# A change to a kernel

A Trainium2 kernel in raw Bass. Each change is traced through the code before it is run; then its result is given, and at the end why.

## The inputs

From the reference program:

~~~python
D_MODEL = 1024
BATCH = 1
SEQ = 1024
DEPTH = 1
POOL_WINDOWS = (2, 4, 8, 16)
N_POOL_GROUPS = len(POOL_WINDOWS)
POOL_WIDTH = D_MODEL
POOL_GROUP = POOL_WIDTH // N_POOL_GROUPS
HEAD_DIM = 64
N_Q_HEADS = D_MODEL // HEAD_DIM
N_KV_HEADS = 2
GQA_GROUP = N_Q_HEADS // N_KV_HEADS
WINDOW = 128
BLOCK = 128
ROPE_DIM = HEAD_DIM // 4
ROPE_THETA = 500000.0
Q_WIDTH = N_Q_HEADS * HEAD_DIM
KV_WIDTH = N_KV_HEADS * HEAD_DIM
D_FF = 2816
CONV_WIDTH = 3
EPS = 1e-6
IN_WIDTH = POOL_WIDTH + Q_WIDTH + 2 * KV_WIDTH + 2 * D_MODEL
DEPTH_2 = 2
CTX_LEN = 256
GRID_W = 64
Q_BLOCK = 128
ROPE_THETA_2 = 10000.0
NORM_EPS = 1e-6
N_MIXERS = 2
GQA_HEADS = 16
GQA_KV_HEADS = 4
GQA_GROUP_2 = GQA_HEADS // GQA_KV_HEADS
GQA_HEAD_DIM = 64
GQA_WIDTH = GQA_HEADS * GQA_HEAD_DIM
GQA_KV_WIDTH = GQA_KV_HEADS * GQA_HEAD_DIM
GQA_IN_COLS = 2 * GQA_KV_WIDTH + 2 * GQA_WIDTH
GQA_CTX_COLS = 2 * GQA_KV_WIDTH
MLA_HEADS = 16
MLA_NOPE = 64
MLA_ROPE = 32
MLA_V = 64
MLA_Q_LORA = 384
def setup_inputs(seed=0):
    out = dict(first_inputs(seed))
    for name, value in second_inputs(seed + 1).items():
        if name != "x":
            out[name + "_2"] = value
    return out
def setup_inputs(seed=0):
    import zlib
    import numpy as np
    out = dict(_drawn_inputs(seed))
    spreads = {}
    factors = {'b_gate': 2.956,
     'q_norm': 8.0,
     'k_norm': 8.0,
     'sinks': 8.0,
     'conv_b': 4.179,
     'ctx_2': 8.0,
     'c_ctx_2': 4.734,
     'l0_b_mod_2': 8.0,
     'l0_norm_2': 8.0,
     'l0_q_norm_2': 8.0,
     'l0_k_norm_2': 8.0,
     'l1_b_mod_2': 8.0,
     'l1_norm_2': 8.0,
     'l1_kv_a_norm_2': 8.0,
     'l1_q_a_norm_2': 8.0,
     'l1_w_q_b_2': 5.495,
     'l1_q_norm_2': 8.0,
     'l1_k_nope_norm_2': 8.0,
     'l1_k_rope_norm_2': 8.0}
    for name, (base, spread) in spreads.items():
        noise = np.random.default_rng([zlib.crc32(name.encode()), seed]).standard_normal(out[name].shape)
        drawn = base * np.exp(spread * noise) if base else spread * noise
        out[name] = __import__('jax').numpy.asarray(drawn.astype(out[name].dtype))
    for name, factor in factors.items():
        out[name] = (out[name] * factor).astype(out[name].dtype)
    return out
~~~

## The kernel

This version passes the check below. Parts that the changes do not touch are left out, as marked.

~~~python
from contextlib import ExitStack
import numpy as np
import concourse.bass as bass
from concourse import mybir
F32 = mybir.dt.float32
R32 = mybir.dt.float32r
I32 = mybir.dt.int32
ALU = mybir.AluOpType
ACT = mybir.ActivationFunctionType
AX = mybir.AxisListType
P = 128
D = 1024
KT = D // P
S = 1024
CTX = 256
N = S + CTX
C = 512
# ... lines 18 to 21 left out
WINDOWS = (2, 4, 8, 16)
PAD = 16
MASKED = -1e30
LN_EXP = "natural_log_exp_and_others"
CHUNKS_X = [(0, C), (C, C)]
CHUNKS_ALL = [(0, C), (C, C), (S, CTX)]
FFN_GROUPS = [(0, 6), (6, 6), (12, 6), (18, 4)]
VEC_PARTS = [
# ... lines 30 to 32 left out
    ("l1_kn_gain", 1), ("l1_kr_gain", 1), ("inv_freq", 1), ("sin_sign", 1),
# ... lines 34 to 36 left out
for _name, _w in VEC_PARTS:
    VEC_AT[_name] = _n
    _n += _w
NVEC = _n
# ... lines 41 to 48 stand in the diff
for _g, (_f0, _nf) in enumerate(FFN_GROUPS):
    PLAN.append((f"up{_g}", "w_up", 2 * _f0, 2 * _nf, 1024, 2))
    PLAN.append((f"down{_g}", "w_down" if _nf == 6 else "w_down_last", 8 * _g if _nf == 6 else 0, 8, _nf * P, 2))
# ... lines 52 to 60 left out
        self.name, self.array, self.first, self.panels, self.cols, upp = spec
        self.units_of = {"kv": [2, 8], "l0_v": [10, 0]}.get(self.name) or [upp] * self.panels
        self.upp = upp
        self.p0, self.u0 = p0, u0
# ... lines 65 to 71 left out
STREAM = {s.name: s for s in STREAMS}
# ... lines 73 to 75 left out
SPLIT_CREDIT = 2
EVAC_CREDIT = 4
def mixed_program(nc, A, out):
    ctx = ExitStack()
    with ctx:
        def sem(name):
            return ctx.enter_context(nc.semaphore(name))
        def dram(name, shape):
            return nc.dram_tensor(name, shape, F32, kind="Internal").ap()
        class Scope:
            def __init__(self):
                self.stack = ExitStack()
            def sb(self, name, shape, dt=F32, side="left"):
                return self.stack.enter_context(nc.sbuf_tensor(name, shape, dt, side=side))
            def close(self):
                self.stack.close()
        base = Scope()
        w_stage = [base.sb(f"w_stage{s}", [P, 1024]) for s in range(2)]
        w_hi = [base.sb(f"w_hi{s}", [P, 1024], R32) for s in range(2)]
        w_lo = [base.sb(f"w_lo{s}", [P, 1024], R32) for s in range(2)]
# ... lines 96 to 103 left out
        PB = [ctx.enter_context(nc.psum_tensor(f"PB{b}", [P, C], F32)) for b in range(3)]
        PMX = ctx.enter_context(nc.psum_tensor("PMX", [P, 3 * C], F32))
        PD = [ctx.enter_context(nc.psum_tensor(f"PD{b}", [P, C], F32)) for b in range(2)]
        BANK = [PB[0][:, :], PB[1][:, :], PB[2][:, :], PMX[:, 0:C]]
        SIDE = [PD[0][:, :], PD[1][:, :]]
        def vec(name, k=0, rows=P):
            at = VEC_AT[name] + k
            return VEC[0:rows, at:at + 1]
# ... lines 112 to 116 left out
        w_loaded = [sem(f"w_loaded{s}") for s in range(2)]
        w_hi_done = sem("w_hi_done")
        w_split = sem("w_split")
        units_done = sem("units_done")
        unit_evac = sem("unit_evac")
        phase_end, pe_phase_end = sem("phase_end"), sem("pe_phase_end")
        vec_loaded = sem("vec_loaded")
        x_loaded = [sem(f"x_loaded{h}") for h in range(2)]
        ended = {}
        def end_phase(eng, name, wait=True):
            k = ended[name] = ended.get(name, 0) + 1
            eng.drain().then_inc(pe_phase_end if name == "pe" else phase_end, 1)
            if wait:
                wait_phase(eng, k, name != "pe")
        def wait_phase(eng, k, on_pe=True):
# ... lines 132 to 140 stand in the diff
            return A[st.array][st.first + idx, :, :]
        def load_next(sp, st, i, last):
            for s in range(2):
                nxt, idx = (st.next, s) if last else (st, i * 2 + 2 + s)
                if nxt is None:
                    return
                sp.wait_ge(w_split, idx + (SPLIT_CREDIT + nxt.p0 - 1))
                sp.dma_start(w_stage[s][:, 0:nxt.cols], panel_src(nxt, idx)).then_inc(w_loaded[s], 16)
        def split_panel(pool, st, s, pair, used, idx):
            pool.wait_ge(w_loaded[s], pair * 16 + 16)
            if used is not None:
                pool.wait_ge(units_done, used)
            z = zero[:, 0:1].to_broadcast([P, st.cols])
            pool.tensor_tensor(w_hi[s][:, 0:st.cols], w_stage[s][:, 0:st.cols], z, ALU.add).then_inc(w_hi_done, 1)
            pool.wait_ge(w_hi_done, idx + (st.p0 + 1))
            pool.tensor_tensor(w_lo[s][:, 0:st.cols], w_stage[s][:, 0:st.cols],
                               w_hi[s][:, 0:st.cols].bitcast(F32), ALU.subtract).then_inc(w_split, 1)
        def split_stream(pool, st):
            def body(i, last):
                for s in range(2):
                    if not last:
                        split_panel(pool, st, s, i + (st.p0 // 2 + 1), i * (2 * st.upp) + (st.u0 + (s + 1) * st.upp),
                                    i * 2 + 2 + s)
                    elif st.next is not None:
                        done = st.u0 + sum(st.units_of[:st.panels - 1 + s])
                        split_panel(pool, st.next, s, st.next.p0 // 2, done, s)
            pairs(pool, st.panels // 2, body)
        def ring_sp(sp, st, beside=None):
            def body(i, last):
                if beside is not None:
                    beside(i)
                load_next(sp, st, i, last)
            pairs(sp, st.panels // 2, body)
        def split3(pe, ps, wh, wl, xh, xl, first, last):
            pe.matmul(ps, wh, xh, start=first, stop=False)
            pe.matmul(ps, wh, xl, start=False, stop=False)
# ... lines 177 to 200 stand in the diff
            with dve.Fori(0, st.panels // 2) as i:
                for u in range(U):
                    s, c = divmod(u, len(chunks))
                    o, n = chunks[c]
                    dve.wait_ge(units_done, i * U + (st.u0 + u + 1))
                    x = X[:, bass.ds(i * 2 + s, 1), o:o + n].rearrange("p o n -> p (o n)")
                    ps = BANK[u % banks][:, 0:n]
                    if gate is None:
                        dve.tensor_tensor(x, ps, x, ALU.add).then_inc(unit_evac, 1)
                    else:
                        dve.scalar_tensor_tensor(out=x, in0=ps, scalar=gate(i * 2 + s, c), in1=x, op0=ALU.mult,
                                                 op1=ALU.add).then_inc(unit_evac, 1)
# ... lines 213 to 216 left out
        const_ready = sem("const_ready")
# ... lines 218 to 273 left out
        class Norm:
# ... lines 275 to 285 left out
            def act(self, act, loaded=None):
                kt = self.kt
# ... lines 288 to 326 left out
            def ready(self, pe):
                return lambda c, k: pe.wait_ge(self.lo, self.j0 + c * self.kt + k + 1)
            def dve(self, dve):
                for ci, (o, n) in enumerate(self.chunks):
                    dve.wait_ge(self.rs, 2 * (self.c0 + ci) + 2)
                    def low(k):
                        j = ci * self.kt + k
                        dve.wait_ge(self.hi, self.j0 + j + 1)
                        dve.scalar_tensor_tensor(out=self.HL[:, k, o:o + n], in0=self.T[j % 2][:, 0:n],
                                                 scalar=self.shift(k, ci), in1=self.HH[:, k, o:o + n].bitcast(F32),
                                                 op0=ALU.add, op1=ALU.subtract).then_inc(self.lo, 1)
                    for k in range(self.kt):
# ... lines 339 to 341 left out
                        dve.scalar_tensor_tensor(out=self.T[j % 2][:, 0:n], in0=self.src[:, self.first + k, o:o + n],
                                                 scalar=self.gain(k, ci), in1=self.RS[ci % 2][:, 0:n],
                                                 op0=ALU.mult, op1=ALU.mult).then_inc(self.t, 1)
                        if k:
                            low(k - 1)
                    low(self.kt - 1)
        mix1 = Scope()
        MIX = mix1.sb("MIX", [P, KT, S])
# ... lines 350 to 363 stand in the diff
        pool_win = sem("pool_window")
        pool_res = sem("pool_result")
        pool_hi, pool_lo = sem("pool_hi_done"), sem("pool_lo_done")
# ... lines 367 to 413 stand in the diff
            dve.wait_ge(pool_pad, 3)
            dve.wait_ge(corr_loaded, 16)
# ... lines 416 to 423 stand in the diff
                    lo += step
                    dve.tensor_tensor(dst[:, lo:], src[:, lo:], src[:, lo - step:PAD + S - step], ALU.add)\
                       .then_inc(pool_win, 1)
# ... lines 427 to 429 left out
                dve.tensor_tensor(src[:, PAD:2 * PAD], src[:, PAD:2 * PAD], CORR[:, g * PAD:(g + 1) * PAD], ALU.mult)\
                   .then_inc(pool_win, 1)
                w_count += 1
                dve.wait_ge(pool_win, w_count)
                res = SB if src is SA else SA
# ... lines 435 to 441 stand in the diff
            def __init__(self, name, scope):
                def two(what, dt=F32):
                    return [scope.sb(f"{name}_{what}{b}", [P, C], dt) for b in range(2)]
                self.ZG, self.SQ, self.RS = two("zg"), two("sq"), two("rs")
                self.QH, self.QL = two("qh", R32), two("ql", R32)
                self.ZS, self.T1 = scope.sb(f"{name}_zs", [P, C]), scope.sb(f"{name}_t1", [P, C])
        head_sems = [sem(f"heads_{x}") for x in ("squares", "mean", "rsqrt", "link", "split", "stored0", "stored1")]
        heads_before = [0, 0]
        class Heads:
            def __init__(self, units, bufs, rows, dim, gain, sums, tables, mask):
# ... lines 452 to 454 left out
                (self.sq, self.mean, self.rs, self.link, self.split, *self.stored) = head_sems
# ... lines 456 to 469 left out
            def dve_finish(self, dve, evac, j, b, o, n, pair):
# ... lines 471 to 473 left out
                def link(ins):
                    step[0] += 1
                    ins.then_inc(self.link, 1)
                    dve.wait_ge(self.link, j * self.links + (self.l0 + step[0]))
# ... lines 478 to 507 left out
        def body_units(st, chunks, per_panel=1):
            return [(s, m, c, o, n) for s in range(2) for m in range(per_panel) for c, (o, n) in enumerate(chunks)]
        def lagged(eng, st, U, begin, finish, finish_first=False):
            begin(0, 0)
            def body(i, last):
                for u in range(1, U + 1):
                    if finish_first:
                        finish(i, u - 1)
                    if u < U or not last:
                        begin(i + u // U, u % U)
                    if not finish_first:
                        finish(i, u - 1)
            pairs(eng, st.panels // 2, body)
        def heads_act(act, hd, st, chunks, banks, per_panel=1):
# ... lines 522 to 529 left out
        def heads_dve(dve, hd, st, chunks, per_panel=1):
# ... lines 531 to 533 left out
            def body(i, last):
                for u in range(U):
                    hd.dve_finish(dve, i * U + (EVAC_CREDIT + st.u0 + u + 1), i * U + u, u % 2, units[u][3], units[u][4],
                                  i * (U // 2) + u // 2)
            pairs(dve, st.panels // 2, body)
        def heads_pe(pe, hd, st, chunks, banks, HH, HL, kt=KT, per_panel=1, width=P, ready=None):
            units = body_units(st, chunks, per_panel)
            U = len(units)
            def products(i, u):
# ... lines 543 to 546 left out
                ps = BANK[u % banks][0:width, 0:n]
                for k in range(kt):
# ... lines 549 to 551 left out
                    mm = split3(pe, ps, w_hi[s][:, at:at + width], w_lo[s][:, at:at + width],
# ... lines 553 to 555 left out
        def heads_sp(sp, hd, st, chunks, stores, per_panel=1):
            units = body_units(st, chunks, per_panel)
            U = len(units)
            def body(i, last):
                load_next(sp, st, i, last)
                for u, (s, m, c, o, n) in enumerate(units):
                    rows, hi, lo = stores(i, s, m, o, n)
                    hd.sp_store(sp, i * U + u, u % 2, hi, lo, rows, n)
# ... lines 564 to 567 left out
        class Values:
# ... lines 569 to 575 left out
            def pe(self, pe, st, first, panels, tiles, u_first, HH, HL, kt, banks):
                for j, (s, t) in enumerate(self.units(tiles, panels)):
# ... lines 578 to 581 left out
                    ps = BANK[(u_first + j) % banks][:, 0:self.width]
                    for k in range(kt):
                        w = slice(k * self.width, (k + 1) * self.width)
                        tok = slice(t * P, (t + 1) * P)
                        mm = split3(pe, ps, HH[:, k, tok], HL[:, k, tok], w_hi[slot][:, w], w_lo[slot][:, w],
                                    k == 0, k == kt - 1)
                    mm.then_inc(units_done, 1)
            def act(self, act, st, panels, tiles, u_first, banks):
                for j, _ in enumerate(self.units(tiles, panels)):
                    act.wait_ge(units_done, st.u0 + u_first + j + 1)
                    if j >= 2:
                        act.wait_ge(self.stored[j % 2], 32 * (j // 2))
                    act.activation(self.VH[j % 2][:, :], BANK[(u_first + j) % banks][:, 0:self.width], ACT.Copy).then_inc(self.hi, 1)
            def dve(self, dve, st, panels, tiles, u_first, banks):
                for j, _ in enumerate(self.units(tiles, panels)):
                    dve.wait_ge(self.hi, j + 1)
                    dve.tensor_tensor(self.VL[j % 2][:, :], BANK[(u_first + j) % banks][:, 0:self.width],
                                      self.VH[j % 2][:, :].bitcast(F32), ALU.subtract).then_inc(unit_evac, 1)
            def sp(self, sp, st, panels, tiles, u_first):
                for j, (s, t) in enumerate(self.units(tiles, panels)):
                    sp.wait_ge(unit_evac, EVAC_CREDIT + st.u0 + u_first + j + 1)
                    for d, v in ((vh_d, self.VH), (vl_d, self.VL)):
                        sp.dma_start(d[t, :, s * self.width:(s + 1) * self.width], v[j % 2][:, :].bitcast(F32))\
                          .then_inc(self.stored[j % 2], 16)
# ... lines 606 to 619 stand in the diff
        heads_q1 = Heads(16, hb1, P, 64, vec("q_gain"), blocks[:, :], (COS1, SIN1), MASK1)
        heads_k1 = Heads(2, hb1, P, 64, vec("k_gain"), blocks[:, :], (COS1, SIN1), MASK1)
        values1 = Values("v1", q1, P)
        q1.close()
        rope1.close()
        def rope1_sp(sp):
            sp.dma_start(POS_I[:, :], A["positions"][0, :].partition_broadcast(P)).then_inc(pos_loaded, 16)
        def rope1_dve(dve):
            count = [0]
            def link(ins):
                count[0] += 1
                ins.then_inc(rope_link, 1)
                dve.wait_ge(rope_link, count[0])
            magic = 1.5 * 2.0 ** 23
            two_pi = 2.0 * np.pi
            c1 = 6.28125
            c2 = float(np.float32(np.round((two_pi - c1) * 2.0 ** 20) / 2.0 ** 20))
            c3 = float(np.float32(two_pi - c1 - c2))
            dve.wait_ge(pos_loaded, 16)
            link(dve.tensor_copy(ANG[:, :], POS_I[:, :]))
            link(dve.tensor_scalar(ANG[:, :], ANG[:, :], vec("inv_freq"), None, ALU.mult))
            link(dve.tensor_scalar(TURN[:, :], ANG[:, :], 1.0 / two_pi, magic, ALU.mult, ALU.add))
            link(dve.tensor_scalar(TURN[:, :], TURN[:, :], magic, None, ALU.subtract))
            for c in (c1, c2, c3):
                link(dve.scalar_tensor_tensor(out=ANG[:, :], in0=TURN[:, :], scalar=-c, in1=ANG[:, :],
                                              op0=ALU.mult, op1=ALU.add))
            pi = float(np.nextafter(np.float32(np.pi), np.float32(0)))
            link(dve.tensor_scalar(COS1[:, :], ANG[:, :], two_pi / 4, None, ALU.add))
            link(dve.tensor_scalar(TURN[:, :], COS1[:, :], pi, -two_pi, ALU.is_gt, ALU.mult))
# ... lines 649 to 656 stand in the diff
            act.activation(SIN1[:, :], ANG[:, :], ACT.Sin).then_inc(rope_sin, 1)
        def rows_of(d, first, count, o, n):
            return d[bass.ds(first, count), o:o + n]
        def q1_sp(sp):
            heads_sp(sp, heads_q1, STREAM["q"], CHUNKS_X,
                     lambda i, s, m, o, n: (slice(0, P), rows_of(qh_d, i * 256 + s * P, P, o, n),
                                            rows_of(ql_d, i * 256 + s * P, P, o, n)))
        def kv1_sp(sp):
            st = STREAM["kv"]
# ... lines 666 to 671 left out
        def kv1_pe(pe):
            st = STREAM["kv"]
            pe.wait_ge(w_split, SPLIT_CREDIT + st.p0 + 1)
            for c, (o, n) in enumerate(CHUNKS_X):
                unit_begin(pe, st.u0 + c, 4)
                for k in range(KT):
                    w = slice(k * P, (k + 1) * P)
                    mm = split3(pe, BANK[c], w_hi[0][:, w], w_lo[0][:, w], HH[:, k, o:o + n], HL[:, k, o:o + n],
# ... lines 680 to 699 left out
        B = P
# ... lines 701 to 729 left out
        X = base.sb("X", [P, KT, N], side="right")
# ... lines 731 to 740 left out
        def gate_parts(K):
            g, k = divmod(K, HALF)
            res = []
# ... lines 744 to 808 left out
        def swa_pe(pe):
            def gate(m, k0, k1):
# ... lines 811 to 815 left out
                for k in range(k0, k1):
                    w = slice(k * P, (k + 1) * P)
                    mm = split3(pe, gate_ps[m % 2], w_hi[slot][:, w], w_lo[slot][:, w], HH[:, k, tok], HL[:, k, tok],
# ... lines 819 to 821 left out
            def maxima(K):
# ... lines 823 to 831 left out
                for h in range(2):
                    mx = swa_MX.rearrange("p (h s) -> p h s", h=2)[:, h, 0:m]
                    pe.matmul(mx, swa_Q1[q][:, h, t * B:(t + 1) * B], swa_K1[:, lo_:lo_ + m], start=True, stop=False)
                    mm = pe.matmul(mx, ident[:, :], swa_MQ[:, 2 * B - m:], start=False, stop=True)
# ... lines 836 to 853 left out
            def values(K):
# ... lines 855 to 860 left out
                for x, (kt_, b, at) in enumerate(parts):
                    ph, pl = swa_PH[b % 4][:, :, at:at + B], swa_PL[b % 4][:, :, at:at + B]
                    pe.matmul(o, swa_V1[:, kt_, :], ph, start=(x == 0), stop=False)
                    pe.matmul(o, swa_V1[:, kt_, :], pl, start=False, stop=False)
                    mm = pe.matmul(o, swa_V2[:, kt_, :], ph, start=False, stop=(x == len(parts) - 1))
# ... lines 866 to 872 stand in the diff
            for g in range(2):
                K0 = g * HALF
                if g:
# ... lines 876 to 971 left out
        def swa_pool(pool):
            def panel_hi(j):
                pool.wait_ge(w_loaded[j % 2], (GATES.p0 + j) // 2 * 16 + 16)
                pool.wait_ge(units_done, GATES.u0 + 2 * j - 2)
                pool.tensor_tensor(w_hi[j % 2][:, :], w_stage[j % 2][:, :], zero[:, 0:1].to_broadcast([P, 1024]), ALU.add)\
                    .then_inc(w_hi_done, 1)
            def panel_lo(j):
                pool.wait_ge(w_hi_done, GATES.p0 + j + 1)
                pool.tensor_tensor(w_lo[j % 2][:, :], w_stage[j % 2][:, :], w_hi[j % 2][:, :].bitcast(F32),
                                   ALU.subtract).then_inc(w_split, 1)
            AFTER = {0: 4, 6: 5, 11: 6, 16: 7, 22: 8, 27: 9, 32: 11, 35: 12, 40: 13, 46: 14, 51: 15, 56: 16, 62: 17}
# ... lines 983 to 989 stand in the diff
                    panel_hi(10)
                    panel_lo(10)
                pool.wait_ge(a1["hi"], K + 1)
                pool.tensor_tensor(swa_PL[K % 4][:, :, 0:m], swa_PF[K % 2][:, :, 0:m],
                                   swa_PH[K % 4][:, :, 0:m].bitcast(F32), ALU.subtract).then_inc(a1["lo"], 1)
# ... lines 995 to 998 left out
        def swa_dve(dve):
# ... lines 1000 to 1003 left out
            dve.tensor_scalar(swa_NS[:, :], VEC[:, at:at + HEADS], -8.0, None, ALU.mult).then_inc(a1["const"], 1)
# ... lines 1005 to 1130 left out
        FH = ffn.sb("ffn_hi", [P, KT, S], R32)
        FL = ffn.sb("ffn_lo", [P, KT, S], R32)
        n2 = Scope()
        norm2 = Norm("norm2", n2, CHUNKS_X, lambda k, c: vec("ffn_norm", k), lambda k, c: zero[:, :], FH, FL, X)
# ... lines 1135 to 1140 left out
        conv_pad, conv_step, silu_done, hidden = sem("conv_pad"), sem("conv_step"), sem("silu_done"), sem("hidden")
        CR_CONV, CR_HID = 6, 3
        ffn.close()
        mods.close()
        def mods_beside(dve, m0):
            def beside(i, u):
# ... lines 1147 to 1155 left out
        def out_dve(dve):
# ... lines 1157 to 1159 left out
            add_residual(dve, STREAM["out"], CHUNKS_X, 4, beside=mods_beside(dve, 0))
        def ffn_sp(sp):
            for g in range(len(FFN_GROUPS)):
                ring_sp(sp, STREAM[f"up{g}"])
# ... lines 1164 to 1187 stand in the diff
            dve.sem_inc(conv_step, CR_CONV)
            dve.sem_inc(hidden, CR_HID)
            for g, (f0, nf) in enumerate(FFN_GROUPS):
                st = STREAM[f"up{g}"]
                with dve.Fori(0, nf) as i:
                    for s in range(2):
                        dve.wait_ge(unit_evac, i * 4 + (EVAC_CREDIT + st.u0 + 2 * s + 2))
                        dve.wait_ge(hidden, i * 3 + (3 * f0 + CR_HID))
# ... lines 1196 to 1199 left out
                        dve.tensor_scalar(y, CU[s][:, 2:2 + S], w(2), VEC[:, bass.ds(i + (VEC_AT["conv_b"] + col), 1)],
                                          ALU.mult, ALU.add).then_inc(conv_step, 1)
                        for j in (1, 0):
                            dve.wait_ge(conv_step, i * 6 + (6 * f0 + CR_CONV + 3 * s + 2 - j))
                            dve.scalar_tensor_tensor(out=y, in0=CU[s][:, j:j + S], scalar=w(j), in1=y,
                                                     op0=ALU.mult, op1=ALU.add).then_inc(conv_step, 1)
                    dve.wait_ge(conv_step, i * 6 + (6 * f0 + CR_CONV + 6))
# ... lines 1207 to 1215 left out
        class SiluGates:
# ... lines 1217 to 1233 left out
            def sp(self, sp):
                def body(i, last):
                    load_next(sp, self.st, i, last)
                    for u in range(self.U):
                        s, c = divmod(u, len(self.chunks))
                        o, n = self.chunks[c]
                        sp.wait_ge(unit_evac, i * self.U + (EVAC_CREDIT + self.st.u0 + u + 1))
                        sp.dma_start(gate_d[bass.ds(i * 2 + s, 1), :, o:o + n].rearrange("o p n -> (o p) n"),
                                     self.G[u][:, 0:n]).then_inc(self.stored[u], 16)
# ... lines 1243 to 1251 left out
        class Attention:
# ... lines 1253 to 1295 left out
            def tasks(self, k, last):
                q, kk = divmod(k, self.SB // 2)
                res, n_tile, n_group = [], 0, 0
# ... lines 1299 to 1306 left out
            def run(self, eng, step, finish):
                for k in range(self.LAG):
                    step(0, k, False)
                def body(i, last):
                    for k in range(self.LAG, self.SB + self.LAG):
                        if k < self.SB or not last:
                            step(i + k // self.SB, k % self.SB, last)
                        finish(i, k - self.LAG)
                pairs(eng, HEADS // 2, body)
            def wait_lo(self, eng, i, k):
# ... lines 1317 to 1319 left out
                count = sum(1 for x in range(k + 1) if self.dve_lo(x) == mine)
# ... lines 1321 to 1339 left out
            def sp(self, sp):
# ... lines 1341 to 1347 left out
                def body(i, last):
                    sp.wait_ge(self.pv, i * self.SB + CR_PV2)
                    self.load_kv(sp, 1, kv_row(i, 1))
                    self.load_q(sp, 1, i * 2 + 1)
                    sp.wait_ge(self.fin, i * (2 * self.NC) + CR_FIN2)
                    sp.dma_start(self.G[:, :], gate_d[bass.ds(i, 1), :, 0:self.nq].rearrange("o p n -> (o p) n"))\
                      .then_inc(self.gate_loaded, 16)
                    if not last:
                        sp.wait_ge(self.pv, i * self.SB + (CR_PV2 + self.SB // 2))
                        self.load_kv(sp, 0, kv_row(i + 1, 0))
                        self.load_q(sp, 0, i * 2 + 2)
                pairs(sp, HEADS // 2, body)
            def pe(self, pe):
# ... lines 1361 to 1364 left out
                SB, NC = self.SB, self.NC
                mr = self.dim if self.mla else P
                def maxima(i, q, c, t, tile, first_of_head, head):
# ... lines 1368 to 1371 left out
                    kt = self.keys[c]
                    lo_, hi_ = kt[0] * P, (kt[-1] + 1) * P
                    for s in range(lo_, hi_, C):
                        e = min(s + C, hi_)
                        mm = pe.matmul(PMX[:, s - lo_:e - lo_], self.Q[q][0][0:mr, o:o + P], self.K[q][0][0:mr, s:e],
# ... lines 1377 to 1384 left out
                def scores(i, k):
                    q, c, t, first, _ = self.steps[k]
# ... lines 1387 to 1392 left out
                    K, Q = self.K[q], self.Q[q]
                    if self.mla:
                        pe.matmul(s, K[0][0:97, keys], Q[0][0:97, o:o + n], start=True, stop=False)
                        pe.matmul(s, K[0][0:96, keys], Q[1][:, o:o + n], start=False, stop=False)
                        mm = pe.matmul(s, K[1][:, keys], Q[0][0:96, o:o + n], start=False, stop=True)
                    else:
                        pe.matmul(s, K[0][:, keys], Q[0][:, o:o + n], start=True, stop=False)
                        mm = pe.matmul(s, K[1][:, keys], Q[1][:, o:o + n], start=False, stop=True)
                    mm.then_inc(self.scores, 1)
                def values(i, k):
                    q, c, t, first, last_ = self.steps[k]
# ... lines 1404 to 1423 left out
            def act(self, act):
# ... lines 1425 to 1427 left out
                SB, NC = self.SB, self.NC
# ... lines 1429 to 1464 left out
            def pool(self, pool):
                pool.sem_inc(self.lo_pool, self.n_pool)
                def body(i, last):
                    for k in range(self.SB):
                        if not self.dve_lo(k):
                            self.low(pool, i, k)
                pairs(pool, HEADS // 2, body)
            def dve(self, dve):
                SB, NC, R = self.SB, self.NC, 2 * self.NT
# ... lines 1474 to 1525 left out
        LH = lay0.sb("l0_hi", [P, KT, N], R32)
        LL = lay0.sb("l0_lo", [P, KT, N], R32)
# ... lines 1528 to 1565 left out
        NT = N // P
# ... lines 1567 to 1569 left out
        def l0v_pe(pe):
# ... lines 1571 to 1573 left out
            for t in range(NT):
                unit_begin(pe, st.u0 + t, 4)
                tok = slice(t * P, (t + 1) * P)
                for k in range(KT):
                    w = slice(k % 4 * 256, k % 4 * 256 + 256)
                    mm = split3(pe, BANK[t % 4][:, 0:256], LH[:, k, tok], LL[:, k, tok], w_hi[k // 4][:, w],
# ... lines 1580 to 1597 left out
        def l0out_sp(sp):
            st = STREAM["l0_out"]
            conds_sp(sp, cond_s0)
            def body(i, last):
                mods_sp(sp, i * 2 + 16, mod_w0)
                load_next(sp, st, i, last)
                mods_sp(sp, i * 2 + 17, mod_w0)
# ... lines 1605 to 1608 left out
        def l0out_dve(dve):
            split_l0.dve(dve)
            dve.wait_ge(cond_ready, 4)
            def beside(i, u):
# ... lines 1613 to 1670 left out
        def rotate_kr(dve):
            r = slice(64, 96)
            y, z, h = KRY[r, :], KRS[r, :], KRH[r, 0, :]
            count = [0]
            def link(ins):
                count[0] += 1
                ins.then_inc(kr_link, 1)
                dve.wait_ge(kr_link, count[0])
# ... lines 1679 to 1735 left out
        out_stored = sem("out_stored")
        def l1_gate(n, c):
            return MOD[:, :, 0:1][:, bass.ds(n + 40, 1), :].rearrange("p o n -> p (o n)")
        def store_out(sp):
            st = STREAM["l1_out"]
            def body(i, last):
                load_next(sp, st, i, last)
                for u in range(4):
                    s, c = divmod(u, 2)
                    sp.wait_ge(unit_evac, i * 4 + (EVAC_CREDIT + st.u0 + u + 1))
                    sp.dma_start(out[bass.ds(i * 2 + s, 1), :, c * C:(c + 1) * C].rearrange("o p n -> (o p) n"),
                                 X[:, bass.ds(i * 2 + s, 1), c * C:(c + 1) * C].rearrange("p o n -> p (o n)"))\
                      .then_inc(out_stored, 16)
            pairs(sp, st.panels // 2, body)
            sp.wait_ge(out_stored, 16 * 16)
        block = ctx.enter_context(nc.Block())
# ... lines 1752 to 1764 stand in the diff
            kv1_sp(sp)
            end_phase(sp, "sp")
            swa_sp(sp)
# ... lines 1768 to 1802 left out
            end_phase(sp, "sp")
            store_out(sp)
        @block.scalar
# ... lines 1806 to 1815 stand in the diff
            kv1_act(act)
            end_phase(act, "act")
            swa_act(act)
# ... lines 1819 to 1821 left out
            norm2.act(act)
# ... lines 1823 to 1858 left out
            end_phase(act, "act")
            split_l1.act(act)
        @block.vector
# ... lines 1862 to 1872 stand in the diff
            kv1_dve(dve)
            end_phase(dve, "dve")
            swa_dve(dve)
# ... lines 1876 to 1878 left out
            norm2.dve(dve)
# ... lines 1880 to 1915 left out
            add_residual(dve, STREAM["l1_out"], CHUNKS_X, 4, gate=l1_gate)
        @block.tensor
        def _(pe):
            end_phase(pe, "pe")
# ... lines 1920 to 1926 stand in the diff
            kv1_pe(pe)
            end_phase(pe, "pe", wait=False)
            swa_pe(pe)
            end_phase(pe, "pe")
            split1.pe(pe, STREAM["out"], CHUNKS_X, 4)
            end_phase(pe, "pe")
            norm2.pe(pe)
            end_phase(pe, "pe", wait=False)
# ... lines 1935 to 1937 left out
            end_phase(pe, "pe", wait=False)
            l0q_pe(pe)
            end_phase(pe, "pe", wait=False)
            l0k_pe(pe)
            end_phase(pe, "pe", wait=False)
            l0v_pe(pe)
            end_phase(pe, "pe", wait=False)
# ... lines 1945 to 1953 left out
            end_phase(pe, "pe", wait=False)
            gates1.pe(pe, EH, EL)
            end_phase(pe, "pe", wait=False)
            norm_kv.pe(pe)
            end_phase(pe, "pe", wait=False)
            norm_qa.pe(pe)
            end_phase(pe, "pe", wait=False)
            norm_kr.pe(pe)
            end_phase(pe, "pe", wait=False)
            l1kn_pe(pe)
            end_phase(pe, "pe", wait=False)
            l1v_pe(pe)
            end_phase(pe, "pe", wait=False)
            l1q_pe(pe)
            end_phase(pe, "pe")
            mla.pe(pe)
            end_phase(pe, "pe")
            split_l1.pe(pe, STREAM["l1_out"], CHUNKS_X, 4)
# ... lines 1972 to 1988 stand in the diff
def _panels(w, width, kt=None):
    k, m = w.shape
    return np.ascontiguousarray(w.reshape(k // P, P, m // width, width).transpose(2, 1, 0, 3)).reshape(m // width, P, -1)
# ... lines 1992 to 2100 left out
~~~

## The check

Each version is built for the chip and then run in the instruction-level simulator with its race detector on. The run must end, and the outputs must be finite and agree with the reference within bounds. A version can fail by a data race, a semaphore race, a deadlock, NaN or inf, wrong values, a read of memory that it has not written, or a refusal by the build. The simulator fills memory that was never written with NaN and refuses most reads of bytes that still belong to an earlier tile.

## Change 1, to the kernel above

~~~diff
--- before.py
+++ after.py
@@ -41,8 +41,7 @@
 CONST_AT = {"ident": 0, "ones": 128, "blocks": 256, "mask_t": 384, "mask_q": 384 + 512, "corr": 384 + 512 + 256}
 NCONST = 384 + 512 + 256 + 64
 PLAN = [
-    ("u_a", "w_u", 0, 4, 1024, 2), ("pool_a", "w_pool", 0, 2, 512, 4),
-    ("u_b", "w_u", 4, 4, 1024, 2), ("pool_b", "w_pool", 2, 2, 512, 4),
+    ("u", "w_u", 0, 8, 1024, 2), ("pool", "w_pool", 0, 4, 512, 4),
     ("q", "w_q", 0, 8, 1024, 2), ("kv", "w_kv", 0, 2, 1024, None),
     ("gates", "w_go", 0, 16, 1024, 2), ("out", "w_go", 16, 8, 1024, 2),
 ]
@@ -132,9 +131,11 @@
             eng.wait_ge(phase_end, 3 * k)
             if on_pe:
                 eng.wait_ge(pe_phase_end, k)
-        def pairs(eng, count, body):
-            if count > 1:
-                with eng.Fori(0, count - 1) as i:
+        def pairs(eng, count, body, peel=False):
+            if peel:
+                body(0, False)
+            if count > 1 + peel:
+                with eng.Fori(int(peel), count - 1) as i:
                     body(i, False)
             body(count - 1, True)
         def panel_src(st, idx):
@@ -177,24 +178,51 @@
             return pe.matmul(ps, wl, xh, start=False, stop=last)
         def unit_begin(pe, n, bank_lag):
             pe.wait_ge(unit_evac, n + (EVAC_CREDIT + 1 - bank_lag))
-        def project(pe, st, chunks, HH, HL, banks, kt=KT, ready=None, beside=None):
+        def project(pe, st, chunks, HH, HL, banks, kt=KT, ready=None, beside=None, first=None):
+            def product(s, c, k, bank):
+                o, n = chunks[c]
+                w = slice(k * P, (k + 1) * P)
+                return split3(pe, BANK[bank][:, 0:n], w_hi[s][:, w], w_lo[s][:, w], HH[:, k, o:o + n], HL[:, k, o:o + n],
+                              k == 0, k == kt - 1)
+            def together():
+                for s in range(2):
+                    pe.wait_ge(w_split, SPLIT_CREDIT + st.p0 + s + 1)
+                pe.wait_ge(unit_evac, EVAC_CREDIT + st.u0)
+                for c in range(len(chunks)):
+                    for k in range(kt):
+                        ready(c, k)
+                        mms = [product(s, c, k, s * len(chunks) + c) for s in range(2)]
+                    for mm in mms:
+                        mm.then_inc(units_done, 1)
+            def last_k_after():
+                for s in range(2):
+                    pe.wait_ge(w_split, SPLIT_CREDIT + st.p0 + s + 1)
+                    for c in range(2):
+                        unit_begin(pe, st.u0 + 2 * s + c, 4)
+                        for k in range(kt - 1):
+                            if s == 0 and c == 0:
+                                ready(c, k)
+                            product(s, c, k, 2 * s + c)
+                ready(0, kt - 1)
+                for u in range(4):
+                    product(u // 2, u % 2, kt - 1, u).then_inc(units_done, 1)
             def body(i, last):
+                if first is not None and isinstance(i, int) and i == 0:
+                    {"together": together, "last_k_after": last_k_after}[first]()
+                    return
                 for s in range(2):
                     pe.wait_ge(w_split, i * 2 + (SPLIT_CREDIT + st.p0 + s + 1))
                     for c, (o, n) in enumerate(chunks):
                         u = s * len(chunks) + c
                         unit_begin(pe, i * st.upp * 2 + (st.u0 + u), banks)
-                        ps = BANK[u % banks][:, 0:n]
                         for k in range(kt):
                             if ready is not None and s == 0:
                                 ready(c, k)
-                            w = slice(k * P, (k + 1) * P)
-                            mm = split3(pe, ps, w_hi[s][:, w], w_lo[s][:, w], HH[:, k, o:o + n], HL[:, k, o:o + n],
-                                        k == 0, k == kt - 1)
+                            mm = product(s, c, k, u % banks)
                         mm.then_inc(units_done, 1)
                 if beside is not None:
                     beside(i)
-            pairs(pe, st.panels // 2, body)
+            pairs(pe, st.panels // 2, body, peel=first is not None)
         def add_residual(dve, st, chunks, banks, gate=None, beside=None):
             U = 2 * len(chunks)
             dve.wait_ge(unit_evac, EVAC_CREDIT + st.u0)
@@ -350,14 +378,20 @@
         h1 = Scope()
         HH = h1.sb("h1_hi", [P, KT, S], R32, "right")
         HL = h1.sb("h1_lo", [P, KT, S], R32, "right")
+        rope1 = Scope()
+        COS1 = rope1.sb("cos1", [P, S])
+        SIN1 = rope1.sb("sin1", [P, S])
         n1 = Scope()
+        POS_I = n1.sb("pos_i", [P, S], I32)
+        ANG, TURN = n1.sb("ang", [P, S]), n1.sb("turn", [P, S])
+        pos_loaded, rope_link, rope_sin = sem("pos_loaded"), sem("rope_link"), sem("rope_sin")
         X0 = n1.sb("X0", [P, KT, S])
         norm1 = Norm("norm1", n1, CHUNKS_X, lambda k, c: vec("attn_norm", k), lambda k, c: zero[:, :], HH, HL, X0)
         n1.close()
         pool_scope = Scope()
         UP, SA, SB = [pool_scope.sb(f"pool_{x}", [P, PAD + S]) for x in ("u", "sa", "sb")]
-        POOLH = pool_scope.sb("pool_hi", [P, 4, S], R32)
-        POOLL = pool_scope.sb("pool_lo", [P, 4, S], R32)
+        POOLH = pool_scope.sb("pool_hi", [P, KT, S], R32)
+        POOLL = pool_scope.sb("pool_lo", [P, KT, S], R32)
         CORR = pool_scope.sb("pool_corr", [P, 4 * PAD])
         corr_loaded = sem("corr_loaded")
         pool_pad = sem("pool_pad")
@@ -367,47 +401,46 @@
         pool_scope.close()
         def pool_sp(sp):
             sp.dma_start(CORR[:, :], A["const"][:, CONST_AT["corr"]:CONST_AT["corr"] + 4 * PAD]).then_inc(corr_loaded, 16)
-            for name in ("u_a", "pool_a", "u_b", "pool_b"):
+            for name in ("u", "pool"):
                 ring_sp(sp, STREAM[name])
         def pool_pe(pe):
-            for half in range(2):
-                st = STREAM["u_" + "ab"[half]]
-                project(pe, st, CHUNKS_X, HH, HL, 4, ready=norm1.ready(pe) if half == 0 else None)
-                st = STREAM["pool_" + "ab"[half]]
-                pe.wait_ge(pool_lo, 4 * half + 4)
-                for s in range(2):
-                    pe.wait_ge(w_split, SPLIT_CREDIT + st.p0 + s + 1)
-                    for m in range(2):
-                        for c, (o, n) in enumerate(CHUNKS_X):
-                            u = s * 4 + m * 2 + c
-                            unit_begin(pe, st.u0 + u, 4)
-                            for k in range(2):
-                                w = slice(k * 256 + m * P, k * 256 + m * P + P)
-                                mm = split3(pe, BANK[u % 4], w_hi[s][:, w], w_lo[s][:, w],
-                                            POOLH[:, 2 * s + k, o:o + n], POOLL[:, 2 * s + k, o:o + n], k == 0, k == 1)
-                            mm.then_inc(units_done, 1)
+            project(pe, STREAM["u"], CHUNKS_X, HH, HL, 4, ready=norm1.ready(pe), first="together")
+            st = STREAM["pool"]
+            for g in range(4):
+                s = g % 2
+                pe.wait_ge(w_split, SPLIT_CREDIT + st.p0 + g + 1)
+                pe.wait_ge(pool_lo, 2 * g + 2)
+                for m in range(2):
+                    for c, (o, n) in enumerate(CHUNKS_X):
+                        u = g * 4 + m * 2 + c
+                        unit_begin(pe, st.u0 + u, 4)
+                        for k in range(2):
+                            w = slice(k * 256 + m * P, k * 256 + m * P + P)
+                            mm = split3(pe, BANK[u % 4], w_hi[s][:, w], w_lo[s][:, w],
+                                        POOLH[:, 2 * g + k, o:o + n], POOLL[:, 2 * g + k, o:o + n], k == 0, k == 1)
+                        mm.then_inc(units_done, 1)
         def pool_act(act):
-            for half in range(2):
-                st = STREAM["u_" + "ab"[half]]
-                for t in range(4):
-                    j = half * 4 + t
-                    if j:
-                        act.wait_ge(pool_res, j)
-                    for c in range(2):
-                        act.wait_ge(units_done, st.u0 + 2 * t + c + 1)
-                        act.activation(UP[:, PAD + c * C:PAD + c * C + C], BANK[(2 * t + c) % 4], ACT.Copy)\
-                           .then_inc(unit_evac, 1)
-                    act.wait_ge(pool_res, j + 1)
-                    if half:
-                        act.wait_ge(units_done, STREAM["pool_a"].u0 + 8)
-                    act.activation(POOLH[:, t, :], (SB if WINDOWS[j // 2] in (2, 8) else SA)[:, PAD:], ACT.Copy)\
-                       .then_inc(pool_hi, 1)
-                st = STREAM["pool_" + "ab"[half]]
-                for u in range(8):
-                    act.wait_ge(units_done, st.u0 + u + 1)
-                    tile = half * 4 + u // 2
-                    act.activation(MIX[:, tile, (u % 2) * C:(u % 2) * C + C], BANK[u % 4], ACT.Copy,
-                                   scale=vec("pool_scale", tile)).then_inc(unit_evac, 1)
+            st, sp_ = STREAM["u"], STREAM["pool"]
+            def mixed(u):
+                act.wait_ge(units_done, sp_.u0 + u + 1)
+                tile = u // 2
+                act.activation(MIX[:, tile, (u % 2) * C:(u % 2) * C + C], BANK[u % 4], ACT.Copy,
+                               scale=vec("pool_scale", tile)).then_inc(unit_evac, 1)
+            for j in range(8):
+                if j:
+                    act.wait_ge(pool_res, j)
+                for c in range(2):
+                    u = 2 * j + c
+                    act.wait_ge(units_done, st.u0 + ((1, 3, 2, 4)[u] if u < 4 else u + 1))
+                    act.activation(UP[:, PAD + c * C:PAD + c * C + C], BANK[u % 4], ACT.Copy).then_inc(unit_evac, 1)
+                if j == 7:
+                    for u in range(4):
+                        mixed(u)
+                act.wait_ge(pool_res, j + 1)
+                act.activation(POOLH[:, j, :], (SB if WINDOWS[j // 2] in (2, 8) else SA)[:, PAD:], ACT.Copy)\
+                   .then_inc(pool_hi, 1)
+            for u in range(4, 16):
+                mixed(u)
         def pool_dve(dve):
             for t in (UP, SA, SB):
                 dve.memset(t[:, 0:PAD], 0.0).then_inc(pool_pad, 1)
@@ -416,8 +449,7 @@
             w_count = 0
             for j in range(8):
                 g = j // 2
-                u0 = STREAM["u_" + "ab"[j // 4]].u0 + 2 * (j % 4) + 2
-                dve.wait_ge(unit_evac, EVAC_CREDIT + u0)
+                dve.wait_ge(unit_evac, EVAC_CREDIT + STREAM["u"].u0 + 2 * j + 2)
                 src, dst, other, lo = UP, SA, SB, 0
                 for d in range(g + 1):
                     step = 1 << d
@@ -435,7 +467,7 @@
                 dve.scalar_tensor_tensor(out=res[:, PAD:], in0=src[:, PAD:], scalar=1.0 / WINDOWS[g], in1=UP[:, PAD:],
                                          op0=ALU.mult, op1=ALU.subtract).then_inc(pool_res, 1)
                 dve.wait_ge(pool_hi, j + 1)
-                dve.tensor_tensor(POOLL[:, j % 4, :], res[:, PAD:], POOLH[:, j % 4, :].bitcast(F32), ALU.subtract)\
+                dve.tensor_tensor(POOLL[:, j, :], res[:, PAD:], POOLH[:, j, :].bitcast(F32), ALU.subtract)\
                    .then_inc(pool_lo, 1)
                 dve.wait_ge(pool_lo, j + 1)
         class HeadBuffers:
@@ -606,14 +638,6 @@
                 n = tiles * panels
                 for b in range(2):
                     sp.wait_ge(self.stored[b], 32 * ((n + 1 - b) // 2))
-        rope1 = Scope()
-        COS1 = rope1.sb("cos1", [P, S])
-        SIN1 = rope1.sb("sin1", [P, S])
-        rope_tmp = Scope()
-        POS_I = rope_tmp.sb("pos_i", [P, S], I32)
-        ANG, TURN = rope_tmp.sb("ang", [P, S]), rope_tmp.sb("turn", [P, S])
-        pos_loaded, rope_link, rope_sin = sem("pos_loaded"), sem("rope_link"), sem("rope_sin")
-        rope_tmp.close()
         q1 = Scope()
         hb1 = HeadBuffers("heads1", q1)
         MASK1 = [(r + 8 if r % 16 < 8 else r - 8) for r in range(32)]
@@ -649,8 +673,10 @@
             link(dve.tensor_tensor(COS1[:, :], COS1[:, :], TURN[:, :], ALU.add))
             link(dve.tensor_scalar(COS1[:, :], COS1[:, :], pi, -pi, ALU.min, ALU.max))
             link(dve.tensor_scalar(ANG[:, :], ANG[:, :], pi, -pi, ALU.min, ALU.max))
+        def rope1_sign(dve):
             dve.wait_ge(rope_sin, 2)
-            link(dve.tensor_scalar(SIN1[:, :], SIN1[:, :], vec("sin_sign"), None, ALU.mult))
+            dve.tensor_scalar(SIN1[:, :], SIN1[:, :], vec("sin_sign"), None, ALU.mult).then_inc(rope_link, 1)
+            dve.wait_ge(rope_link, 13)
         def rope1_act(act):
             act.wait_ge(rope_link, 12)
             act.activation(COS1[:, :], COS1[:, :], ACT.Sin).then_inc(rope_sin, 1)
@@ -866,7 +892,7 @@
                 mm.then_inc(a1["pv"], 1)
             for m in range(2):
                 gate(m, 0, KT)
-            wait_phase(pe, 6)
+            wait_phase(pe, 5)
             gate(2, 0, KT)
             gate(3, 0, KT)
             pe.wait_ge(a1["const"], 6)
@@ -983,7 +1009,7 @@
             for j in (2, 3):
                 panel_hi(j)
                 panel_lo(j)
-            wait_phase(pool, 6)
+            wait_phase(pool, 5)
             for K in range(STEPS):
                 m = 2 * B if K % 8 < 7 else B
                 if K == HALF:
@@ -1164,24 +1190,29 @@
                 ring_sp(sp, STREAM[f"down{g}"], (lambda i: mods_sp(sp, i + (4 * g + 4), mod_w)) if g < MODS_IN else None)
         def ffn_pe(pe):
             for g, (f0, nf) in enumerate(FFN_GROUPS):
-                project(pe, STREAM[f"up{g}"], CHUNKS_X, FH, FL, 4, ready=norm2.ready(pe) if g == 0 else None)
+                project(pe, STREAM[f"up{g}"], CHUNKS_X, FH, FL, 4, ready=norm2.ready(pe) if g == 0 else None,
+                        first="together" if g == 0 else None)
                 project(pe, STREAM[f"down{g}"], CHUNKS_X, HIDH, HIDL, 4, kt=nf,
-                        ready=lambda c, k: pe.wait_ge(hidden, CR_HID + 3 * (f0 + k + 1)))
+                        ready=lambda c, k: pe.wait_ge(hidden, CR_HID + 3 * (f0 + k + 1)), first="last_k_after")
         def ffn_act(act):
             act.wait_ge(conv_pad, 2)
             for g, (f0, nf) in enumerate(FFN_GROUPS):
                 st = STREAM[f"up{g}"]
                 act.wait_ge(unit_evac, EVAC_CREDIT + st.u0)
-                with act.Fori(0, nf) as i:
+                def body(i, done):
                     for u in range(4):
                         s, c = divmod(u, 2)
-                        act.wait_ge(units_done, i * 4 + (st.u0 + u + 1))
+                        act.wait_ge(units_done, i * 4 + (st.u0 + done[u]))
                         if c == 0:
                             act.wait_ge(conv_step, i * 6 + (6 * f0 + 3 * s + 3))
                         act.activation(CU[s][:, 2 + c * C:2 + c * C + C], BANK[u], ACT.Copy).then_inc(unit_evac, 1)
                         if u == 2:
                             act.wait_ge(conv_step, i * 6 + (6 * f0 + CR_CONV + 3))
                             act.activation(CY[0][:, :], CY[0][:, :], ACT.Silu).then_inc(silu_done, 1)
+                if g == 0:
+                    body(0, (1, 3, 2, 4))
+                with act.Fori(int(g == 0), nf) as i:
+                    body(i, (1, 2, 3, 4))
         def ffn_dve(dve):
             for s in range(2):
                 dve.memset(CU[s][:, 0:2], 0.0).then_inc(conv_pad, 1)
@@ -1752,13 +1783,12 @@
         @block.sync
         def _(sp):
             setup_sp(sp)
+            rope1_sp(sp)
             end_phase(sp, "sp")
             sp.wait_ge(x_loaded[0], 128)
             sp.wait_ge(x_loaded[1], 16)
             end_phase(sp, "sp")
             pool_sp(sp)
-            end_phase(sp, "sp")
-            rope1_sp(sp)
             end_phase(sp, "sp")
             q1_sp(sp)
             end_phase(sp, "sp")
@@ -1806,10 +1836,9 @@
         def _(act):
             end_phase(act, "act")
             norm1.act(act, lambda c: act.wait_ge(x_loaded[c], (128, 16)[c]))
+            rope1_act(act)
             end_phase(act, "act")
             pool_act(act)
-            end_phase(act, "act")
-            rope1_act(act)
             end_phase(act, "act")
             heads_act(act, heads_q1, STREAM["q"], CHUNKS_X, 4)
             end_phase(act, "act")
@@ -1862,11 +1891,11 @@
         def _(dve):
             setup_dve(dve)
             end_phase(dve, "dve")
+            rope1_dve(dve)
             norm1.dve(dve)
+            rope1_sign(dve)
             end_phase(dve, "dve")
             pool_dve(dve)
-            end_phase(dve, "dve")
-            rope1_dve(dve)
             end_phase(dve, "dve")
             heads_dve(dve, heads_q1, STREAM["q"], CHUNKS_X)
             end_phase(dve, "dve")
@@ -1920,7 +1949,6 @@
             norm1.pe(pe)
             end_phase(pe, "pe", wait=False)
             pool_pe(pe)
-            end_phase(pe, "pe", wait=False)
             end_phase(pe, "pe", wait=False)
             heads_pe(pe, heads_q1, STREAM["q"], CHUNKS_X, 4, HH, HL)
             end_phase(pe, "pe", wait=False)
@@ -1972,17 +2000,17 @@
         @block.gpsimd
         def _(pool):
             setup_pool(pool)
-            for name in ("u_a", "pool_a", "u_b", "pool_b", "q", "kv"):
+            for name in ("u", "pool", "q", "kv"):
                 split_stream(pool, STREAM[name])
-            wait_phase(pool, 6)
+            wait_phase(pool, 5)
             swa_pool(pool)
             for name in ("out", "up0", "down0", "up1", "down1", "up2", "down2", "up3", "down3", "l0_q", "l0_k", "l0_v", "l0_g",):
                 split_stream(pool, STREAM[name])
-            wait_phase(pool, 15)
+            wait_phase(pool, 14)
             gqa.pool(pool)
             for name in ("l0_out", "l1_a", "l1_g", "l1_kn", "l1_v", "l1_q",):
                 split_stream(pool, STREAM[name])
-            wait_phase(pool, 26)
+            wait_phase(pool, 25)
             mla.pool(pool)
             for name in ("l1_out",):
                 split_stream(pool, STREAM[name])
~~~

### Trace

1. Hunks in order.
 - PLAN: `u_a/pool_a/u_b/pool_b` become `u` (8 panels, 2 units each) and `pool` (4 panels, 4 units each).
 - `pairs`: gains `peel`, so trip 0 is emitted in Python.
 - `project`: gains `first`, with `together` and `last_k_after`. These touch BANK 0..3, w_hi/w_lo, w_split, unit_evac and units_done.
 - Scopes: COS1/SIN1 move below n1; POS_I/ANG/TURN move into n1; POOLH/POOLL grow to KT tiles.
 - `pool_sp/pe/act/dve`: one u pass, then the pool pass. ACT waits on units_done in the order (1,3,2,4).
 - Rope: tables move beside norm1, and the sign step becomes `rope1_sign`.
 - `wait_phase` numbers drop by one.
 - `ffn_pe`: up0 uses `together`, downs use `last_k_after`. `ffn_act` peels trip 0 for g=0.
 - Engine blocks: one phase is removed on sp, act, dve and pe. The gpsimd stream list is renamed.

2. Stream bases. Old panels before q: 4+2+4+2 = 12; new: 8+4 = 12. Old units: 8+8+8+8 = 32; new: 16+16 = 32. So q.p0 = 12 and q.u0 = 32 both ways, and every later count holds. For u, p0 = 0 and u0 = 0; for pool, p0 = 8 and u0 = 16.

3. `pairs` with peel. For u, count = 4: body(0, False), Fori(1, 3), body(3, True), which is four trips. For down3, nf = 4 and there are 8 panels: the same. For up3, peel is off. In `body`, `isinstance(i, int) and i == 0` catches only the peeled call. The trip count is right.

4. Producer order in `together`, u stream. PE waits w_split 3 and 4 (2+0+s+1) and unit_evac 4. Then for c=0, k=0..7, it issues s=0 into bank 0 and s=1 into bank 2. After k=7, `mm.then_inc(units_done, 1)` goes on both last matmuls: bank 0 gives 1, bank 2 gives 2. Only then does c=1 begin: s=0 into bank 1 gives 3, s=1 into bank 3 gives 4. Four accumulation groups sit in four different banks, so `start` flags do not clear one another.

5. Does ACT evacuate the right bank? `(1, 3, 2, 4)[u]`: u=0 bank 0 at 1, u=1 bank 1 at 3, u=2 bank 2 at 2, u=3 bank 3 at 4. These match step 4. For u=4 the wait is 5, and the general path issues bank 0 after `unit_begin(pe, 4, 4)`, that is unit_evac >= 5, the first evacuation. That closes. `ffn_act` uses the same tuple with `st.u0 + done[u]`.

6. Who else waits on units_done for this stream? `split_stream` on gpsimd, which the diff leaves unchanged apart from names. For i=0, s=0 the used count is `i * (2 * st.upp) + (st.u0 + (s + 1) * st.upp)` = 0+0+2 = 2. For s=1 it is 4. The old meaning of units_done >= 2 was that both chunks of panel 0 were finished. What does 2 mean now?

7. By step 4, value 2 arrives when banks 0 and 2 are complete, so only chunk 0 of both panels. Panel 0's chunk 1 has not run: PE still has to issue `product(0, 1, k, 1)` for k=0..7, each reading `w_hi[0][:, w]` and `w_lo[0][:, w]`.
 Gpsimd, past `pool.wait_ge(units_done, used)` with used = 2, executes `pool.tensor_tensor(w_hi[0][:, 0:1024], w_stage[0]..., z, ALU.add)` for panel 2, then overwrites w_lo[0].

8. Could another wait on gpsimd's side hold that write back? It waits `w_loaded[0]` >= (0+0//2+1)*16+16 = 32, the second load into w_stage[0]. SP issues that load in `load_next` once w_split >= 2+2+0-1 = 3, which is panel 0's split. That split happened before PE even started this stream, so this wait does not hold the load until chunk 1 is done.
 The later `w_hi_done` wait is gpsimd's own. No unit_evac or pool_lo wait appears. PE waits on nothing that gpsimd raises between c=0 and c=1; its `ready(1, k)` waits on norm1.lo from DVE. PE's reads of w_hi[0] and gpsimd's write are therefore unordered. If the write comes first, chunk 1 of output panel 0 is made with panel 2's weights.

9. Slot 1: used = 4, reached after all four groups, so w_hi[1] is safe. The fault is confined to slot 0. The same arithmetic holds for up0: the split waits up0.u0+2 while `together` has finished only c=0 of both panels. That is a second instance.

10. `last_k_after`, down streams. All increments come at the end, in order u=0,1,2,3. Panel 0's last read is in u=1, which gives value 2, so the reuse wait is sound. `add_residual` waits u0+u+1 in the same order as the banks. `ready(0, kt - 1)` covers the last hidden tile. `ready` for k < kt-1 is called in the first unit only, and hidden is monotonic. Closed.

11. Pool pass. PE waits pool_lo 2g+2 and reads POOLH tiles 2g and 2g+1. ACT at j=7 runs `mixed(0..3)`, needing units 17..20, which need pool_lo 2 and evacuations up to 16. UP for j=7 has just been evacuated, so unit_evac reaches 4+16 and PE can start. Unit 20 (u=4) waits `mixed(0)`. Group 1 needs pool_lo 4, long since given. No cycle appears.

12. Rope. `rope1_dve` links: 1 copy, 2 mult, 3 and 4 turn, 5 to 7 reductions, 8 to 12 the rest; ACT waits 12. `rope1_sign` waits rope_sin 2 and makes link 13. norm1.dve stands before it on DVE and norm1.act before `rope1_act` on ACT, so norm finishes first. ANG is released at a phase end with a drain. Whether VEC is known to be loaded before `rope1_dve` rests on setup lines left out.

13. Phases. Old kv ended phase 6; new sp, act, dve and pe each count 5. The 5, 14 and 25 waits agree with one phase removed.

14. Space at the pool peak, in bytes per partition: weights 24576, MIX 32768, HH+HL 65536, COS1/SIN1 8192, UP/SA/SB 12480, POOLH/POOLL 65536, CORR 256; the sum is 209344. The Trainium skill's SBUF page gives about 208 KiB usable, 212992, leaving 3648. ident, ones and blocks would take about 1536 if fp32; VEC and any other base tiles are in omitted lines, so fit is likely but not shown.

15. Weighing. The slot 0 reuse in `together` is unordered on every schedule: the increment gpsimd waits for precedes, in PE's own program order, eight k-steps that still read w_hi[0] and w_lo[0]. It is reached in the first projection, before any output exists, so the race detector should report it ahead of wrong values. A refusal for space is the only rival that would come earlier, and it depends on unseen sizes. The forecast is a data race on w_hi[0] between gpsimd's split of panel 2 and PE's chunk 1 matmuls.

Verdict before the run: it fails with a data race (chance of passing: 4 in 100).

### Result

The version failed with a data race.

~~~text
RaceCondition: Single-core race (core 0)
WRITE(w_hi0) without proper synchronization with prior op READ(w_hi0) which is PE instruction #66, but this WRITE is only synchronized with PE instructions through #64.
Prior Instruction I-11472 :  PE Matmult out=[dt.float32@PB1_set:[[512, 128], [1, 512]]] in=[dt.float32r@h1_lo_set+512:[[8192, 128], [1, 512]], dt.float32r@w_hi0_set:[[1024, 128], [1, 128]]] start_tensor_calc=False stop_tensor_calc=False tile_size=(128, 128) tile_position=(0, 0) 
Current Instruction I-22323 :  PL TensorTensor wait:S[units_done]>=R[Pool_tmp_22320] out=[dt.float32r@w_hi0_set:[[1024, 128], [1, 1024]]] in=[dt.float32@w_stage0_set:[[1024, 128], [1, 1024]], dt.float32@zero_set:[[1, 128], [0, 1024]]] op=AluOpType.add  update:S[w_hi_done]++1
~~~

## Trying a fix

Steps 7 and 9 found it. `I-22323` is gpsimd's write of `w_hi0` after `units_done` >= 2, ordered after PE through #64; `I-11472`, #66, is chunk 1 into `PB1`. Panel 0 finishes at 3. The split's first trip must wait for 3, likewise for `up0`.

~~~diff
--- before.py
+++ after.py
@@ -158,13 +158,15 @@
                                w_hi[s][:, 0:st.cols].bitcast(F32), ALU.subtract).then_inc(w_split, 1)
         def split_stream(pool, st):
+            peel = st.name in ("u", "up0")
             def body(i, last):
                 for s in range(2):
                     if not last:
-                        split_panel(pool, st, s, i + (st.p0 // 2 + 1), i * (2 * st.upp) + (st.u0 + (s + 1) * st.upp),
+                        late = int(peel and isinstance(i, int) and s == 0)
+                        split_panel(pool, st, s, i + (st.p0 // 2 + 1), i * (2 * st.upp) + (st.u0 + (s + 1) * st.upp + late),
                                     i * 2 + 2 + s)
                     elif st.next is not None:
                         done = st.u0 + sum(st.units_of[:st.panels - 1 + s])
                         split_panel(pool, st.next, s, st.next.p0 // 2, done, s)
-            pairs(pool, st.panels // 2, body)
+            pairs(pool, st.panels // 2, body, peel=peel)
         def ring_sp(sp, st, beside=None):
             def body(i, last):
~~~

Value 3 sits on panel 0's last chunk 1 matmul, after every PE read of `w_hi[0]` and `w_lo[0]`; slot 1 keeps its wait for 4. Peeling preserves trip counts and semaphore totals. PE reaches 3 without panel 2, so no cycle forms. The remaining risk is a later fault in the reordered pool, rope or FFN passes that the first race hid, partly resting on lines left out. Chance of passing: 87 in 100.

The patched version passed the check.

The pass confirms the diagnosis for `u`. The patch cures the fault: the first refill of slot 0 now waits for value 3, the earliest that covers panel 0's last read, and it gives up no needed overlap. The peel is tied to the names `u` and `up0`. A plain count one higher in `split_stream` would also make later trips, whose counts are already right, wait for one unit more than they need. The `up0` share was not tested alone, and the patched version was not run on a chip.

## Why change 1 failed

The deciding rule comes from the code: the count that gpsimd awaits must follow the last read of the panel in that slot. Before the change, PE finished both chunks of panel 0 before panel 1, so value 2 was that sign.

A chip would be exposed too (not run). The Trainium skill's architecture page says that engines run in parallel and are ordered only by semaphores, so chunk 1 could use wrong weights.

The trace in hindsight. The forecast was right. Steps 6 to 8 decided it, and they hold: they set the unchanged gpsimd wait against the new meaning of its count and found no other wait holding the write.

Step 9 named a second instance in `up0`. The failing run stopped before showing it. The patched version mends it in the same way as `u`.

Step 14 left space open on omitted base tiles; the failing version was already built and simulated, so the space sufficed. Step 12's doubt about VEC and step 13's counts of 14 and 25 rested on left-out lines. The patched version keeps both, and the simulator accepts them.

To carry over. When a change reorders matmuls across weight panels under one counting semaphore, list every waiter on it, including the unchanged one that refills the weight slot. Check that each awaited value still follows the work that its waiter relies on: for the refill, the last read of that slot; for an evacuation, the last matmul into that bank.
